# Prefetch hand-off from the input stage to the mixer (buffer order, queue and semaphores), and the matmul order of the expert gate and up projections

A Trainium2 kernel in raw Bass, reviewed for correctness before it was run.

## The reference

~~~python
import math
import jax, jax.numpy as jnp
from jax import lax
import numpy as np
D_MODEL = 1024
BATCH = 1
SEQ = 2048
DEPTH = 1
CTX_LEN = 256
GRID_W = 64
RMS_EPS = 1e-6
ROPE_BASE = 10000.0
GDN_HEADS = 4
GDN_DK = 128
GDN_DV = 128
GDN_QK_W = GDN_HEADS * GDN_DK
GDN_V_W = GDN_HEADS * GDN_DV
CONV_W = 5
CHUNK = 64
N_DIR = 2
FNET_GROUPS = 4
FNET_GROUP_CH = 64
FNET_W = FNET_GROUPS * FNET_GROUP_CH
NA_HEADS = 4
NA_DH = 64
NA_W = NA_HEADS * NA_DH
WIN_R = 8
WIN_C = 16
N_BRANCH = 3
N_EXPERTS = 16
EC_CAPACITY_FACTOR = 2
D_EXPERT = 1024
IN_SPLITS = (GDN_QK_W, GDN_QK_W, GDN_V_W, GDN_V_W, N_DIR * GDN_HEADS, N_DIR * GDN_HEADS,
             FNET_W, NA_W, NA_W, NA_W, N_BRANCH * D_MODEL)
N_IN = sum(IN_SPLITS)
kernel_name = 'hybrid_gdn_fnet_natten_ec_moe_dit'
def split_cols(p):
    idx = np.cumsum(IN_SPLITS)[:-1].tolist()
    return jnp.split(p, idx, axis=-1)
def rmsnorm(x, w):
    xf = x.astype(jnp.float32)
    y = xf * lax.rsqrt(jnp.mean(xf * xf, axis=-1, keepdims=True) + RMS_EPS)
    return (y * w.astype(jnp.float32)).astype(x.dtype)
def l2norm(x):
    xf = x.astype(jnp.float32)
    return (xf * lax.rsqrt(jnp.sum(xf * xf, axis=-1, keepdims=True) + RMS_EPS)).astype(x.dtype)
def axial_rope(x):
    b_, t_, h_, dh = x.shape
    nf = dh // 4
    inv = ROPE_BASE ** (-jnp.arange(nf, dtype=jnp.float32) / nf)
    t = jnp.arange(t_)
    pos = jnp.stack([t // GRID_W, t % GRID_W], axis=-1).astype(jnp.float32)
    ang = pos[:, :, None] * inv
    cos = jnp.cos(ang)[None, :, None]
    sin = jnp.sin(ang)[None, :, None]
    xr = x.astype(jnp.float32).reshape(b_, t_, h_, 2, 2, nf)
    x1, x2 = xr[..., 0, :], xr[..., 1, :]
    out = jnp.stack([x1 * cos - x2 * sin, x2 * cos + x1 * sin], axis=-2)
    return out.reshape(b_, t_, h_, dh).astype(x.dtype)
def short_conv(u, w):
    ch = u.shape[-1]
    return lax.conv_general_dilated(u, w[:, None, :].astype(u.dtype), window_strides=(1,),
                                    padding=[(CONV_W // 2, CONV_W // 2)],
                                    dimension_numbers=('NWC', 'WIO', 'NWC'), feature_group_count=ch)
def gdn_prep(q, k, v, a, b, conv_w, a_log, dt_bias, rotary):
    b_, t_, _ = q.shape
    qkv = jax.nn.silu(short_conv(jnp.concatenate([q, k, v], axis=-1), conv_w))
    q, k, v = jnp.split(qkv, [GDN_QK_W, 2 * GDN_QK_W], axis=-1)
    q = l2norm(q.reshape(b_, t_, GDN_HEADS, GDN_DK))
    k = l2norm(k.reshape(b_, t_, GDN_HEADS, GDN_DK))
    if rotary:
        q = axial_rope(q)
        k = axial_rope(k)
    q = q * (GDN_DK ** -0.5)
    v = v.reshape(b_, t_, GDN_HEADS, GDN_DV)
    a = a.reshape(b_, t_, N_DIR, GDN_HEADS).astype(jnp.float32)
    g = -jnp.exp(a_log.astype(jnp.float32)) * jax.nn.softplus(a + dt_bias.astype(jnp.float32))
    beta = jax.nn.sigmoid(b.reshape(b_, t_, N_DIR, GDN_HEADS).astype(jnp.float32))
    return q, k, v, g, beta
def gdn_chunked(q, k, v, g, beta, s0):
    f32 = jnp.float32
    b_, t_, h_, _ = q.shape
    dv = v.shape[-1]
    n = t_ // CHUNK
    def chunks(a):
        a = a.astype(f32).reshape(b_, n, CHUNK, h_, *a.shape[3:])
        return jnp.moveaxis(jnp.moveaxis(a, 1, 0), 3, 2)
    qc, kc, vc = chunks(q), chunks(k), chunks(v)
    gc = jnp.cumsum(chunks(g), axis=-1)
    bc = chunks(beta)
    kb = kc * bc[..., None]
    vb = vc * bc[..., None]
    tri = jnp.tril(jnp.ones((CHUNK, CHUNK), bool))
    strict = jnp.tril(jnp.ones((CHUNK, CHUNK), bool), -1)
    diff = gc[..., :, None] - gc[..., None, :]
    decay = jnp.where(tri, jnp.exp(jnp.where(tri, diff, 0.0)), 0.0)
    m = jnp.where(strict, jnp.einsum('nbhik,nbhjk->nbhij', kb, kc) * decay, 0.0)
    a_mat = m + jnp.eye(CHUNK, dtype=f32)
    rhs = jnp.concatenate([vb, kb * jnp.exp(gc)[..., None]], axis=-1)
    sol = lax.linalg.triangular_solve(a_mat, rhs, left_side=True, lower=True, unit_diagonal=True)
    u, w = sol[..., :dv], sol[..., dv:]
    qk = jnp.where(tri, jnp.einsum('nbhik,nbhjk->nbhij', qc, kc) * decay, 0.0)
    qg = qc * jnp.exp(gc)[..., None]
    kg = kc * jnp.exp(gc[..., -1:] - gc)[..., None]
    g_last = jnp.exp(gc[..., -1])
    def step(s, inp):
        qg_i, kg_i, u_i, w_i, qk_i, gl_i = inp
        v_new = u_i - jnp.einsum('bhck,bhkv->bhcv', w_i, s)
        o = jnp.einsum('bhck,bhkv->bhcv', qg_i, s) + jnp.einsum('bhij,bhjv->bhiv', qk_i, v_new)
        s = s * gl_i[..., None, None] + jnp.einsum('bhck,bhcv->bhkv', kg_i, v_new)
        return s, o
    s_fin, o = lax.scan(step, s0.astype(f32), (qg, kg, u, w, qk, g_last))
    o = jnp.swapaxes(jnp.moveaxis(o, 0, 1), 2, 3).reshape(b_, t_, h_, dv)
    return o.astype(v.dtype), s_fin
def gdn_bidir(q, k, v, g, beta, s0_fwd, s0_bwd):
    o_f, s_f = gdn_chunked(q, k, v, g[:, :, 0], beta[:, :, 0], s0_fwd)
    fl = lambda a: jnp.flip(a, axis=1)
    o_b, s_b = gdn_chunked(fl(q), fl(k), fl(v), fl(g[:, :, 1]), fl(beta[:, :, 1]), s0_bwd)
    return o_f + fl(o_b), s_f, s_b
def gdn_out(o, z, norm_w):
    b_, t_, _, _ = o.shape
    zh = z.reshape(b_, t_, GDN_HEADS, GDN_DV)
    return (rmsnorm(o, norm_w) * jax.nn.silu(zh)).reshape(b_, t_, GDN_V_W)
def fourier_mix(u):
    b_, t_, _ = u.shape
    ug = u.astype(jnp.float32).reshape(b_, t_, FNET_GROUPS, FNET_GROUP_CH)
    y = jnp.fft.fftn(ug, axes=(1, 3), norm='ortho').real
    return y.reshape(b_, t_, FNET_W).astype(u.dtype)
def na_latent(q, k, v, k_ctx, v_ctx, rpb):
    b_, t_, h_, dh = q.shape
    rows = t_ // GRID_W
    kr = min(WIN_R, rows)
    qg = q.reshape(b_, rows, GRID_W, h_, dh)
    kg = k.reshape(b_, rows, GRID_W, h_, dh)
    vg = v.reshape(b_, rows, GRID_W, h_, dh)
    r_ids = jnp.arange(rows)
    c_ids = jnp.arange(GRID_W)
    r_start = jnp.clip(r_ids - kr // 2, 0, rows - kr)
    c_start = jnp.clip(c_ids - WIN_C // 2, 0, GRID_W - WIN_C)
    col_idx = c_start[:, None] + jnp.arange(WIN_C)
    dc = col_idx - c_ids[:, None] + (WIN_C - 1)
    scale = dh ** -0.5
    n_loc = kr * WIN_C
    def row_block(r):
        rs = r_start[r]
        q_r = lax.dynamic_index_in_dim(qg, r, axis=1, keepdims=False)
        k_r = lax.dynamic_slice_in_dim(kg, rs, kr, axis=1)[:, :, col_idx]
        v_r = lax.dynamic_slice_in_dim(vg, rs, kr, axis=1)[:, :, col_idx]
        dr = rs + jnp.arange(kr) - r + (WIN_R - 1)
        bias = jnp.transpose(rpb[:, dr][:, :, dc], (0, 2, 1, 3))
        s_loc = jnp.einsum('bjhd,bajchd->bhjac', q_r, k_r).astype(jnp.float32) * scale + bias.astype(jnp.float32)
        s_ctx = jnp.einsum('bjhd,blhd->bhjl', q_r, k_ctx).astype(jnp.float32) * scale
        s = jnp.concatenate([s_loc.reshape(b_, h_, GRID_W, n_loc), s_ctx], axis=-1)
        p = jax.nn.softmax(s, axis=-1).astype(v.dtype)
        p_loc = p[..., :n_loc].reshape(b_, h_, GRID_W, kr, WIN_C)
        return (jnp.einsum('bhjac,bajchd->bjhd', p_loc, v_r)
                + jnp.einsum('bhjl,blhd->bjhd', p[..., n_loc:], v_ctx))
    o = lax.map(row_block, r_ids)
    return jnp.transpose(o, (1, 0, 2, 3, 4)).reshape(b_, t_, h_ * dh)
def na_context(q, k, v):
    b_, l_, h_, dh = q.shape
    s = jnp.einsum('blhd,bmhd->bhlm', q, k).astype(jnp.float32) * (dh ** -0.5)
    p = jax.nn.softmax(s, axis=-1).astype(v.dtype)
    return jnp.einsum('bhlm,bmhd->blhd', p, v).reshape(b_, l_, h_ * dh)
def merge(g_raw, oa, ob, oc, w_br_a, w_br_b, w_br_c, w_out):
    ga, gb, gc = jnp.split(jax.nn.sigmoid(g_raw), N_BRANCH, axis=-1)
    y = ga * (oa @ w_br_a) + gb * (ob @ w_br_b) + gc * (oc @ w_br_c)
    return y @ w_out
def mixer(h, hc, w_in, conv_w, a_log, dt_bias, gdn_norm_w, na_qn_w, na_kn_w, na_rpb,
          w_br_a, w_br_b, w_br_c, w_out, need_ctx):
    b_, t_, _ = h.shape
    lc = hc.shape[1]
    qa, ka, va, za, aa, ba, ub, qn, kn, vn, gr = split_cols(h @ w_in)
    qac, kac, vac, zac, aac, bac, ubc, qnc, knc, vnc, grc = split_cols(hc @ w_in)
    ql, kl, vl, gl, bl = gdn_prep(qa, ka, va, aa, ba, conv_w, a_log, dt_bias, True)
    qc_, kc_, vc_, gc_, bc_ = gdn_prep(qac, kac, vac, aac, bac, conv_w, a_log, dt_bias, False)
    zero = jnp.zeros((b_, GDN_HEADS, GDN_DK, GDN_DV), jnp.float32)
    o_ac, s_f, s_b = gdn_bidir(qc_, kc_, vc_, gc_, bc_, zero, zero)
    o_al, _, _ = gdn_bidir(ql, kl, vl, gl, bl, s_f, s_b)
    heads = lambda u: u.reshape(u.shape[0], u.shape[1], NA_HEADS, NA_DH)
    k_ctx = rmsnorm(heads(knc), na_kn_w)
    v_ctx = heads(vnc)
    o_cl = na_latent(rmsnorm(heads(qn), na_qn_w), rmsnorm(heads(kn), na_kn_w), heads(vn), k_ctx, v_ctx, na_rpb)
    y_lat = merge(gr, gdn_out(o_al, za, gdn_norm_w), fourier_mix(ub), o_cl, w_br_a, w_br_b, w_br_c, w_out)
    if not need_ctx:
        return y_lat, None
    o_cc = na_context(rmsnorm(heads(qnc), na_qn_w), k_ctx, v_ctx)
    y_ctx = merge(grc, gdn_out(o_ac, zac, gdn_norm_w), fourier_mix(ubc), o_cc, w_br_a, w_br_b, w_br_c, w_out)
    return y_lat, y_ctx
def expert_choice_ffn(h, w_router, w_gate, w_up, w_down):
    b_, t_, _ = h.shape
    cap = EC_CAPACITY_FACTOR * t_ // N_EXPERTS
    aff = jax.nn.softmax(jnp.einsum('btd,de->bte', h, w_router).astype(jnp.float32), axis=-1)
    top_aff, top_idx = lax.top_k(jnp.swapaxes(aff, 1, 2), cap)
    bidx = jnp.arange(b_)[:, None, None]
    xe = h[bidx, top_idx]
    hid = jax.nn.silu(jnp.einsum('becd,edf->becf', xe, w_gate)) * jnp.einsum('becd,edf->becf', xe, w_up)
    ye = jnp.einsum('becf,efd->becd', hid, w_down) * top_aff[..., None].astype(h.dtype)
    return jnp.zeros_like(h).at[bidx, top_idx].add(ye)
def setup_inputs(seed: int = 0) -> dict:
    key = jax.random.key(seed)
    ks = jax.random.split(key, 26)
    f32 = jnp.float32
    L, D = DEPTH, D_MODEL
    nrm = lambda k, shape, s: jax.random.normal(k, shape, f32) * s
    dt = jnp.exp(jax.random.uniform(ks[11], (L, N_DIR, GDN_HEADS), f32, math.log(1e-3), math.log(1e-1)))
    return {
        'x': nrm(ks[0], (BATCH, SEQ, D), 1.0),
        'c': nrm(ks[1], (BATCH, D), 1.0),
        'ctx': nrm(ks[2], (BATCH, CTX_LEN, D), 1.0),
        'c_ctx': nrm(ks[3], (D,), 1.0),
        'w_mod': nrm(ks[4], (L, D, 6 * D), 0.5 * D ** -0.5),
        'b_mod': nrm(ks[5], (L, 6 * D), 0.01),
        'norm1_w': 1.0 + nrm(ks[6], (L, D), 0.1),
        'norm2_w': 1.0 + nrm(ks[7], (L, D), 0.1),
        'w_in': nrm(ks[8], (L, D, N_IN), D ** -0.5),
        'conv_w': nrm(ks[9], (L, CONV_W, 2 * GDN_QK_W + GDN_V_W), CONV_W ** -0.5),
        'a_log': jnp.log(jax.random.uniform(ks[10], (L, N_DIR, GDN_HEADS), f32, 1.0, 16.0)),
        'dt_bias': dt + jnp.log(-jnp.expm1(-dt)),
        'gdn_norm_w': 1.0 + nrm(ks[12], (L, GDN_DV), 0.1),
        'na_qn_w': 1.0 + nrm(ks[13], (L, NA_DH), 0.1),
        'na_kn_w': 1.0 + nrm(ks[14], (L, NA_DH), 0.1),
        'na_rpb': nrm(ks[15], (L, NA_HEADS, 2 * WIN_R - 1, 2 * WIN_C - 1), 0.1),
        'w_br_a': nrm(ks[16], (L, GDN_V_W, D), GDN_V_W ** -0.5),
        'w_br_b': nrm(ks[17], (L, FNET_W, D), FNET_W ** -0.5),
        'w_br_c': nrm(ks[18], (L, NA_W, D), NA_W ** -0.5),
        'w_out': nrm(ks[19], (L, D, D), D ** -0.5),
        'w_router': nrm(ks[20], (L, D, N_EXPERTS), D ** -0.5),
        'w_e_gate': nrm(ks[21], (L, N_EXPERTS, D, D_EXPERT), D ** -0.5),
        'w_e_up': nrm(ks[22], (L, N_EXPERTS, D, D_EXPERT), D ** -0.5),
        'w_e_down': nrm(ks[23], (L, N_EXPERTS, D_EXPERT, D), D_EXPERT ** -0.5),
    }
def reference(x, c, ctx, c_ctx, w_mod, b_mod, norm1_w, norm2_w, w_in, conv_w, a_log, dt_bias, gdn_norm_w,
              na_qn_w, na_kn_w, na_rpb, w_br_a, w_br_b, w_br_c, w_out, w_router, w_e_gate, w_e_up, w_e_down):
    for i in range(DEPTH):
        last = i == DEPTH - 1
        mod = jax.nn.silu(c) @ w_mod[i] + b_mod[i]
        mod_c = jax.nn.silu(c_ctx) @ w_mod[i] + b_mod[i]
        sh1, sc1, gt1, sh2, sc2, gt2 = jnp.split(mod[:, None, :], 6, axis=-1)
        csh1, csc1, cgt1, csh2, csc2, cgt2 = jnp.split(mod_c[None, None, :], 6, axis=-1)
        h = rmsnorm(x, norm1_w[i]) * (1 + sc1) + sh1
        hc = rmsnorm(ctx, norm1_w[i]) * (1 + csc1) + csh1
        y, yc = mixer(h, hc, w_in[i], conv_w[i], a_log[i], dt_bias[i], gdn_norm_w[i], na_qn_w[i], na_kn_w[i],
                      na_rpb[i], w_br_a[i], w_br_b[i], w_br_c[i], w_out[i], not last)
        x = x + gt1 * y
        h2 = rmsnorm(x, norm2_w[i]) * (1 + sc2) + sh2
        x = x + gt2 * expert_choice_ffn(h2, w_router[i], w_e_gate[i], w_e_up[i], w_e_down[i])
        if not last:
            ctx = ctx + cgt1 * yc
            hc2 = rmsnorm(ctx, norm2_w[i]) * (1 + csc2) + csh2
            ctx = ctx + cgt2 * expert_choice_ffn(hc2, w_router[i], w_e_gate[i], w_e_up[i], w_e_down[i])
    return x
_drawn_inputs = setup_inputs
def setup_inputs(seed=0):
    import zlib
    import numpy as np
    out = dict(_drawn_inputs(seed))
    spreads = {}
    factors = {'ctx': 4.319,
     'b_mod': 6.684,
     'norm2_w': 3.073,
     'a_log': 4.632,
     'gdn_norm_w': 5.456,
     'na_qn_w': 8.0,
     'na_kn_w': 8.0,
     'na_rpb': 8.0}
    for name, (base, spread) in spreads.items():
        noise = np.random.default_rng([zlib.crc32(name.encode()), seed]).standard_normal(out[name].shape)
        drawn = base * np.exp(spread * noise) if base else spread * noise
        out[name] = __import__('jax').numpy.asarray(drawn.astype(out[name].dtype))
    for name, factor in factors.items():
        out[name] = (out[name] * factor).astype(out[name].dtype)
    return out
~~~

## The kernel before

This version passed the check below.

Parts that the change does not touch are left out, as marked.

~~~python
from collections import namedtuple
from contextlib import ExitStack
import numpy as np
import concourse.bass as bass
from concourse import mybir
F32 = mybir.dt.float32
U32 = mybir.dt.uint32
I32 = mybir.dt.int32
F32R = mybir.dt.float32r
ACT = mybir.ActivationFunctionType
ALU = mybir.AluOpType
AX_X = mybir.AxisListType.X
P = 128
D = 1024
KD = D // P
CTX = 256
SEQ = 2048
T = CTX + SEQ
NT = T // P
CT = CTX // P
LT = SEQ // P
POS = NT + CT
EPS = 1e-6
H = 4
DK = 128
CONV = 5
PAD = CONV // 2
CONVW = T + 3 * PAD
CONVO = CONVW - 2 * PAD
GRID = 64
WR, WC = 8, 16
ROWS = SEQ // GRID
DH = 64
HP = 2
FN = 256
E = 16
CAP = 2 * SEQ // E
FE = 1024
NF = FE // P
NW = 3 * NF
RAW, CUT = NW // 2, NF
LEAD = CUT - 1
BLOCKS = [(0, CTX)] + [(CTX + 512 * b, 512) for b in range(4)]
NEG = -1e30
HB = 256
NA = 4
LN_EXP = "natural_log_exp_and_others"
C_ID, C_ONE, C_BLK, C_ROT = 0, P, 2 * P, 3 * P
C_DIR = 4 * P
N_DIRT = 2
C_LEV = C_DIR + 2 * N_DIRT * P
N_LEV = 7
C_WIN = C_LEV + 2 * N_LEV * P
C_FLIP = C_WIN + GRID
C_W = C_FLIP + P
F_C4 = 0
F_N1 = F_C4 + FN
F_TW = F_N1 + 3 * P
F_K2 = F_TW + 2 * (SEQ // P)
F_W = F_K2 + 2 * P
K_SAME, K_PRE, K_BLK = 0, P, 2 * P
K_FOLD = 3 * P
K_SPR = K_FOLD + E // 2
K_HI = K_SPR + 16
K_LO = K_HI + 16
K_TOK = K_LO + 16
K_W = K_TOK + LT
# ... lines 68 to 77 left out
def sbuf(nc, c, name, shape, dt=F32):
    return c.enter_context(nc.sbuf_tensor("sb_" + name, shape, dt))
def psum(nc, c, name, shape=(P, 512), dt=F32):
    return c.enter_context(nc.psum_tensor(name, list(shape), dt))
def sems(nc, c, prefix, names):
    made = {n: nc.alloc_semaphore(prefix + "_" + n) for n in names.split()}
# ... lines 84 to 88 left out
BANKS = 3
NB = len(BLOCKS)
TG = [(j, min(4, NT - j)) for j in range(0, NT, 4)]
NG = len(TG)
NROT = NB - 1
def before(b):
    if b >= BANKS:
        return b - BANKS, 0
    return max(x for x in range(NB) if x % BANKS == b), 1
def windows(eng, window):
    for kind in range(3):
        window((0, kind), (0, kind - 1) if kind > 0 else None, (0, kind - 2) if kind > 1 else None)
    with eng.Fori(1, H) as h:
        for kind in range(3):
            window((h, kind), (h - (kind == 0), (kind + 2) % 3), (h - (kind < 2), (kind + 1) % 3))
    window(None, (H - 1, 2), (H - 1, 1))
    window(None, None, (H - 1, 2))
def delta_inputs(nc, g, consts, eps):
    with ExitStack() as c:
        w = g.ring
        raw = sbuf(nc, c, "raw", [P, 3, CONVW])
        cv = sbuf(nc, c, "cv", [P, CONVO])
        sl = sbuf(nc, c, "sl", [P, 3, T])
        tt = sbuf(nc, c, "turned", [P, NT, P])
        rs = sbuf(nc, c, "rsb", [P, T])
        rope = sbuf(nc, c, "ropeb", [P, 2, SEQ])
        tmp = sbuf(nc, c, "tmp", [P, 512])
        cw = sbuf(nc, c, "cw", [P, H, 3, CONV])
        cc = sbuf(nc, c, "cc", [P, KD, 2])
        cs = sbuf(nc, c, "cs", [P, KD, 2])
        bcol = sbuf(nc, c, "bcol", [P, 2 * KD])
        n1 = sbuf(nc, c, "n1", [P, KD])
        hT = sbuf(nc, c, "hT", [P, KD, T])[:]
        wrow, acc = (g.stage[:, at:at + 2 * 512].rearrange("p (u t) -> p u t", u=2) for at in (0, 2 * 512))
        flat_sl, flat_tt = sl[:].rearrange("p a t -> p (a t)"), tt[:].rearrange("p n c -> p (n c)")
        wcol = [flat_sl[:, i * 2 * D:(i + 1) * 2 * D] for i in range(3)] + [flat_tt[:, 0:2 * D], rs[:, 0:2 * D]]
        SLOTS = len(wcol)
        sqr = rope[:].rearrange("p a t -> p (a t)").rearrange("p (u k t) -> p u k t", u=2, k=4)
        cols = cv[0:2, 0:2 * D]
        ps = psum(nc, c, "p_ps", (P, BANKS, 512))
        pn = psum(nc, c, "pn_ps", (P, 2, 512))
        pr = psum(nc, c, "pr_ps")
        pt = psum(nc, c, "pt_ps", (P, 2, 512))
        swap = [(tmp[:], 0, 512), (consts[:, C_LEV:C_LEV + SEQ - 512], 512, SEQ - 512)]
        QP = P // 4
        s = sems(nc, c, "di", "w0 w1 w2 tab zero conv proj rawp cdone silu sq sum root rec nrm sw0 sw1 mul cos rot tr trc stq stk stv stt "
                 "wi0 wi1 wi2 cld small cst rest wc0 wc1 wc2 wc3 wc4 x0 x1 x2 x3 x4 eps sc used rowe colt mod nsq nadd nsumh nln nrs nmul ha hd hst "
                 "wr0 wr1 part scaled as0 as1 zblk zev")
        s_w = [s.w0, s.w1, s.w2]
# ... lines 138 to 142 left out
        KH = KD // 2
        nrs = acc
        s_st = [s.stq, s.stk]
        FULL = 3 * H
        zstage = [raw[:, u, 0:SEQ] for u in range(2)]
        dst = (g.q_d, g.k_d, g.kt_d, g.vt_d)
        with nc.Block() as block:
            @block.sync
            def _(sp):
# ... lines 152 to 172 left out
                sp.dma_start(consts[:, C_WIN:C_W], g.consts[:, C_WIN:C_W]).then_inc(s.rest, 16)
                sp.wait_ge(s.nsumh, 2 * NB)
                sp.dma_start(rope[:], g.rope).then_inc(s.tab, 16)
                for b, (t0, wd) in enumerate(BLOCKS):
                    sp.wait_ge(s.ha, KH * (b + 1))
                    sp.wait_ge(s.hd, KH * (b + 1))
                    sp.dma_start(g.h_d[:, :, t0:t0 + wd], hT[:, :, t0:t0 + wd]).then_inc(s.hst, 16)
                def store(h, tensor, src, sem):
                    sp.dma_start(tensor[0:NT, :, h].rearrange("n p c -> p n c"), src).then_inc(sem, 16)
                    sp.dma_start(tensor[NT:POS, :, h].rearrange("n p c -> p n c"), src[:, 0:CT]).then_inc(sem, 16)
                def swap_pairs(r, kind):
                    sp.wait_ge(s.nrm, r + 1)
                    for (to, at, wd), sem in zip(swap, s_sw):
                        for q in range(4):
                            sp.dma_start(to[q * QP:(q + 1) * QP], sl[(q ^ 1) * QP:((q ^ 1) + 1) * QP, kind, CTX + at:CTX + at + wd]).then_inc(sem, 16)
                def stores(h):
                    for kind in range(2):
                        swap_pairs(2 * h + kind, kind)
                        sp.wait_ge(s.rot, 2 * (2 * h + kind + 1))
                        store(h, dst[kind], sl[:, kind].rearrange("p (n c) -> p n c", c=P), s_st[kind])
                    for kind in range(2):
                        sp.wait_ge(s.trc, NG * (2 * h + kind + 1))
                        store(h, dst[2 + kind], tt[:], s.stt)
                with nc.sync.Fori(0, H) as h:
                    stores(h)
                sp.dma_start(consts[:, C_LEV:C_WIN], g.consts[:, C_LEV:C_WIN]).then_inc(s.rest, 16)
                for u in range(2):
                    sp.wait_ge(s.zev, NROT * (u + 1))
                    sp.dma_start(g.z_d[u], zstage[u]).then_inc(g.link.z, 16)
                sp.wait_ge(s.hst, 16 * NB)
                for u in range(2):
                    sp.wait_ge(s_as[u], 16 * 4)
                for half, sem in enumerate((g.link.h0, g.link.h1)):
                    sp.dma_start(g.stage[:, half * KH * HB:(half + 1) * KH * HB].rearrange("p (k t) -> p k t", k=KH),
                                 g.h_d[:, half * KH:(half + 1) * KH, CTX:CTX + HB]).then_inc(sem, 16)
                for sem, n in ((s.stq, 32 * H), (s.stk, 32 * H), (s.stt, 64 * H), (s.hst, 16 * NB), (s.rest, 48)):
                    sp.wait_ge(sem, n)
            @block.gpsimd
            def _(pool):
                def add_squares(b):
                    wd = BLOCKS[b][1]
                    for j in range(2):
                        pool.wait_ge(s.nsq, 2 * b + j + 1)
                        nc.gpsimd.tensor_tensor(sqr[:, j, 0:2, 0:wd], sqr[:, j, 0:2, 0:wd], sqr[:, j, 2:4, 0:wd],
                                                ALU.add).then_inc(s.nadd, 1)
                def load_row(i):
                    k, at = i % KD, i // KD * 512
                    pool.dma_start(wrow[:, i % 2], g.w_mod_row[at // (2 * D) * KD + k][:, at % (2 * D):at % (2 * D) + 512]).then_inc(s_wr[i % 2], 16)
                def row_part(i):
                    k, j = i % KD, i // KD
                    dst = acc[:, j % 2]
                    pool.wait_ge(s_wr[i % 2], 16 * (i // 2 + 1))
                    if k == 0:
                        if j < 2:
                            pool.wait_ge(s.nmul, 2 * NB)
                        if j >= 2:
                            pool.wait_ge(s_as[j % 2], 16 * (j // 2))
                        nc.gpsimd.tensor_scalar(dst, wrow[:, i % 2], cs[:, k, 0:1], None, ALU.mult).then_inc(s.part, 1)
                    else:
# ... lines 232 to 238 left out
                    if k == KD - 1:
                        pool.dma_start(g.rowp_d[:, j * 512:(j + 1) * 512], dst).then_inc(s_as[j % 2], 16)
                ROWP = 8 * KD
                for b in range(NB):
                    add_squares(b)
                tiles = [(h, kind) for h in range(H - 1) for kind in range(3)]
                load_row(0)
                load_row(1)
                done = 0
                for n, (h, kind) in enumerate(tiles):
                    pool.wait_ge(s.proj, NB * (3 * h + kind + 1))
                    pool.dma_start(w[:, kind], g.w_ch[kind * H + h + 1]).then_inc(s_w[kind], 16)
                    for i in range(ROWP * n // len(tiles), ROWP * (n + 1) // len(tiles)):
                        row_part(i)
                for n in range(4):
                    if n < 3:
                        pool.wait_ge(s.proj, NB * (FULL - 2 + n))
                    else:
                        pool.wait_ge(s.zblk, NROT)
                    pool.dma_start(w[:, n % 3], g.w_ch[12 + n]).then_inc(g.rings[n % 3], 16)
                for u in range(2):
                    pool.wait_ge(s_as[u], 16 * 4)
            @block.tensor
            def _(pe):
                def project(h, kind, b):
                    t = 3 * h + kind
                    t0, wd = BLOCKS[b]
                    if b == 0 and isinstance(h, int):
                        pe.wait_ge(s_wi[kind], 16)
                    elif b == 0:
                        pe.wait_ge(s_w[kind], 16 * h)
                    bb, back = before(b)
                    pe.wait_ge(s.rawp, NB * (t + 1 - back) + bb + 1)
                    if isinstance(t, int) and t == 0:
                        pe.wait_ge(s.ha, KH * (b + 1))
                        pe.wait_ge(s.hd, KH * (b + 1))
                    for k in range(KD):
                        last = nc.tensor.matmul(ps[:, b % BANKS, 0:wd], w[:, kind, k], hT[:, k, t0:t0 + wd],
                                                start=(k == 0), stop=(k == KD - 1))
                    last.then_inc(s.proj, 1)
                def sums(h, kind):
                    r = 2 * h + kind
                    pe.wait_ge(s.sq, r + 1)
                    for b, (t0, wd) in enumerate(BLOCKS):
                        wait(pe, s.root, NB * r + max(b - 1, 0))
                        nc.tensor.matmul(pn[:, b % 2, 0:wd], g.ones, cv[:, t0:t0 + wd], start=True, stop=True).then_inc(s.sum, 1)
                def transpose(h, kind):
                    m = 2 * h + kind - 1
# ... lines 287 to 290 left out
                    for j, (n0, cnt) in enumerate(TG):
                        wait(pe, s.trc, NG * m + max(j - 1, 0))
                        for i in range(cnt):
                            last = nc.tensor.transpose(pt[:, j % 2, i * P:(i + 1) * P],
# ... lines 295 to 318 left out
                def gate_tile(u, b):
# ... lines 320 to 323 left out
                    if n < BANKS:
                        pe.wait_ge(s.rawp, NB * (FULL + 1))
                    else:
                        pe.wait_ge(s.zev, n - BANKS + 1)
# ... lines 328 to 359 left out
            def _(act):
# ... lines 361 to 363 left out
                def squares(b):
                    t0, wd = BLOCKS[b]
                    act.wait_ge(s_x[b], 16)
                    for j in range(2):
                        wait(act, s.nsumh, 2 * (b - 1) + j + 1)
                        nc.scalar.activation(sqr[:, j, :, 0:wd], hT[:, j * KH:(j + 1) * KH, t0:t0 + wd], ACT.Square).then_inc(s.nsq, 1)
                def inverse_root(b):
                    t0, wd = BLOCKS[b]
# ... lines 372 to 476 left out
            def _(dve):
# ... lines 478 to 519 left out
                def norm(h, kind):
                    dve.wait_ge(s.rec, 2 * h + kind + 1)
                    nc.vector.scalar_tensor_tensor(sl[:, kind], rs[:], DK ** -0.5 if kind == 0 else 1.0, sl[:, kind],
                                                   ALU.mult, ALU.mult).then_inc(s.nrm, 1)
                def rotate(h, kind):
                    r = 2 * h + kind
                    for sem in s_sw:
                        dve.wait_ge(sem, 64 * (r + 1))
                    for to, at, wd in swap:
                        nc.vector.tensor_tensor(to, to, rope[:, 1, at:at + wd], ALU.mult).then_inc(s.mul, 1)
                    nc.vector.tensor_tensor(sl[:, kind, CTX:T], sl[:, kind, CTX:T], rope[:, 0], ALU.mult).then_inc(s.cos, 1)
                    dve.wait_ge(s.mul, 2 * (r + 1))
                    dve.wait_ge(s.cos, r + 1)
# ... lines 533 to 546 left out
def mixer(nc, g):
    ZF = 2
    NZ = H - ZF
    NBA = SEQ // HB
    CHB = HB // P
    KH = KD // 2
    ORDER = [14, 15, 20, 21, 16, 17, 18, 19]
    LAT = [CTX + HB * b for b in range(NBA)]
    FIRST = [(t0, range(NA)) for t0 in LAT]
    SECOND = [(0, (2, 3))] + [(t0, range(NA)) for t0 in LAT]
    ALL = FIRST + SECOND
    ENDS = [sum(len(x) for _, x in ALL[:j + 1]) for j in range(len(ALL))]
    TILES = ENDS[-1]
    ITEMS = TILES - ENDS[NBA - 1]
    NORMED = [(t0, n) for t0, x in SECOND for n in x]
# ... lines 562 to 564 left out
    UNITS = ROWS * HP
    LOC = WR * GRID
    KEYS = LOC + CTX
    KT = KEYS // P
    first_in, last_in = WR // 4, (ROWS - WR // 2) // 2
    N1, N2 = P, SEQ // P
    LO = P // N2
    HI = N1 // LO
    CH = N2 // 2
    NQ = HI // 2
    NROW = 8
# ... lines 576 to 603 left out
    with ExitStack() as c:
        vb = sbuf(nc, c, "vb", [P, NT, 2 * P])
        area = sbuf(nc, c, "area", [P, 4224])
        ft = sbuf(nc, c, "ft", [P, F_W])
        qb = sbuf(nc, c, "qb", [P, 2, 2 * GRID])
        ob = sbuf(nc, c, "ao", [P, 2, P])
        oc = sbuf(nc, c, "aoT", [P, 2, HP, GRID])
        mx = sbuf(nc, c, "mx", [P, 2, 4])
        nw = sbuf(nc, c, "nw", [P, 2])
        par = sbuf(nc, c, "par", [P, 2, 8])
        with ExitStack() as until:
            hx = sbuf(nc, until, "hx", [P, 2, 2, KD, HB], F32R)
            wb = [sbuf(nc, until, f"wy_{part}", [P, NA, KD * P], F32R) for part in ("high", "low")]
            wk = [sbuf(nc, until, f"wk_{part}", [P, KD * (2 * P + 16)], F32R) for part in ("high", "low")]
        free = sbuf(nc, c, "free", [P, 16384])
        v1 = sbuf(nc, c, "v1", [P, LT - 1, 2 * P])
        bank = psum(nc, c, "mix_ps", (P, 8, 512))
        sm = sems(nc, c, "mi", "wt wh wl th tl hh hl blk ev z0 z1 tok vcp acp sq sum root rec nrm v")
        sd = sems(nc, c, "de", "par ea ay beta own sum ex tr row st")
        sa = sems(nc, c, "at", "pad z rp sk bt0 qb sc cx add mx nm ex rc tp ptd pta o oe ot ote st0 st1")
        sf = sems(nc, c, "fo", "ft pa ae pz m zz zst0 zst1 re py ye pq qe st rp rb n2 rsum row n2m")
        s_z = [sm.z0, sm.z1]
        s_st, s_zst = [sa.st0, sa.st1], [sf.zst0, sf.zst1]
        s_h = [g.link.h0, g.link.h1]
        w = g.ring
        wt = area[:, 0:2176]
        zst = area[:, 2176:2176 + 2 * NZ * HB].rearrange("p (s u t) -> p s u t", s=2, u=NZ)
        sq, rs = (area[:, at:at + 2 * 512].rearrange("p (u t) -> p u t", u=2) for at in (2176, 3200))
        hs = [g.stage[:, half * KH * HB:(half + 1) * KH * HB].rearrange("p (k t) -> p k t", k=KH) for half in range(2)]
        def weight(n):
            return [x[:, n % NA] for x in (g.first if n < NA else wb)]
        def normed(i):
            t0, n = NORMED[i]
            if n < 2:
                return g.qn[:, n, t0 - CTX:t0 - CTX + HB], 0
            return g.kn[:, n - 2, t0:t0 + HB], 1
        rpad = area[0:H * 15, 3200:3200 + 127]
        x, y, t, acc, bet = (area[:, n * NT * 8:(n + 1) * NT * 8].rearrange("p (n h) -> p n h", h=8) for n in range(5))
        gdf = area[:, 720:720 + 2 * POS * H].rearrange("p (d n h) -> p d n h", d=2, h=H)
# ... lines 643 to 648 left out
        FREE = free[:]
# ... lines 650 to 669 left out
        with nc.Block() as block:
            @block.sync
            def _(sp):
                def load_h(j):
                    t0 = ALL[j][0]
                    for half in range(2):
                        sp.wait_ge(sm.hl, 2 * (j - 1) + half + 1)
                        sp.dma_start(hs[half], g.h_d[:, half * KH:(half + 1) * KH, t0:t0 + HB]).then_inc(s_h[half], 16)
                load_h(1)
                sp.dma_start(wt, g.w_tok.rearrange("p k c -> p (k c)")).then_inc(sm.wt, 16)
                sp.dma_start(nw[:], g.na_norm).then_inc(sm.wt, 16)
                load_h(2)
                sp.wait_ge(sa.z, 1)
# ... lines 683 to 687 left out
                for j in range(4, len(ALL)):
                    load_h(j)
                sp.wait_ge(sm.vcp, NT)
                sp.wait_ge(sm.blk, TILES)
                sp.dma_start(v1[0:GRID], vb[GRID:P, CT:NT - 1]).then_inc(sm.v, 16)
                sp.dma_start(v1[GRID:P], vb[0:GRID, CT + 1:NT]).then_inc(sm.v, 16)
                sp.wait_ge(sm.nrm, ITEMS)
                sp.wait_ge(sa.sk, 16)
                for h in range(H):
# ... lines 697 to 727 left out
            def _(pool):
# ... lines 729 to 731 left out
                for n in range(NZ, len(ORDER)):
                    wait(pool, sm.wl, n - 2)
                    pool.dma_start(w[:, (n + ZF) % 3], g.w_ch[ORDER[n]]).then_inc(g.rings[(n + ZF) % 3], 16)
                for j in range(NBA):
                    pool.wait_ge(sm.ev, NA * j + NZ)
# ... lines 737 to 743 left out
                def body(i, k):
                    U = 4 * i + k
# ... lines 746 to 754 left out
            def _(pe):
# ... lines 756 to 899 left out
                pe.wait_ge(sf.ft, 16)
                pe.wait_ge(sm.ev, TILES)
                channels(0)
                norm_sum(ITEMS - 1)
# ... lines 904 to 906 left out
                pe.wait_ge(sf.ae, N2)
                pe.wait_ge(sm.root, ITEMS)
                for q in range(CH):
                    positions(q)
                    if q == 1:
                        decay_turn()
                    if q >= CH // 2:
                        row_sum(2 * q - CH)
                        row_sum(2 * q - CH + 1)
                pe.wait_ge(sm.nrm, ITEMS)
                scores(0, 0)
                scores(0, 1)
                pe.wait_ge(sm.v, 32)
                pe.wait_ge(sm.vcp, NT)
                pe.wait_ge(sf.row, NROW)
                units(nc.tensor, body)
# ... lines 923 to 932 left out
            def _(act):
                a = nc.scalar.activation
                def root(i):
                    act.wait_ge(sm.sum, i + 1)
                    wait(act, sm.nrm, i - 1)
                    a(rs[:, i % 2, 0:HB], pn[:, 0:HB], ACT.Sqrt, bias=g.eps[:, 0:1], scale=1.0 / DH).then_inc(sm.root, 1)
                def square(i, done):
                    act.wait_ge(sm.ev, done)
                    wait(act, sm.sum, i - 1)
                    a(sq[:, i % 2, 0:HB], normed(i)[0], ACT.Square).then_inc(sm.sq, 1)
                def high_weight(n):
                    act.wait_ge(g.rings[(n + ZF) % 3], 16 * ((n + ZF) // 3 + 1))
                    a(weight(n)[0], w[:, (n + ZF) % 3].rearrange("p k c -> p (k c)"), ACT.Copy).then_inc(sm.wh, 1)
                def high_rows(j, half):
                    if j >= 2:
                        act.wait_ge(sm.blk, ENDS[j - 2])
                    act.wait_ge(s_h[half], 16 * (j + 1))
                    a(hx[:, j % 2, 0, half * KH:(half + 1) * KH], hs[half], ACT.Copy).then_inc(sm.hh, 1)
                def high_tokens():
                    act.wait_ge(sm.wt, 32)
                    a(wk[0][:], wt, ACT.Copy).then_inc(sm.th, 1)
                def evict(j, t, n):
                    t0 = ALL[j][0]
                    m = ENDS[j] - len(ALL[j][1]) + t
                    act.wait_ge(sm.blk, m + 1)
                    if j < NBA and n < NZ:
                        wait(act, (sm.z0, sm.z1)[j % 2], 16 * (j // 2))
                        a(zst[:, j % 2, n], ps[:, n, 0:HB], ACT.Silu).then_inc(sm.ev, 1)
                    elif j < NBA:
                        a(g.uT[:, n - NZ, t0 - CTX:t0 - CTX + HB], ps[:, n, 0:HB], ACT.Copy).then_inc(sm.ev, 1)
                    else:
                        a(normed(m - ENDS[NBA - 1])[0], ps[:, n, 0:HB], ACT.Copy).then_inc(sm.ev, 1)
                def copy_tokens(j):
                    for c0 in range(CHB):
                        i = ALL[j][0] // P + c0
                        act.wait_ge(sm.tok, i + 1)
                        a(vb[:, i], ptok[:, i % 2, 0:2 * P], ACT.Copy).then_inc(sm.vcp, 1)
                        a(g.ab[:, i], ptok[:, i % 2, 2 * P:2 * P + 16], ACT.Copy).then_inc(sm.acp, 1)
                def copy_channels(n):
                    act.wait_ge(sf.pa, n + 1)
# ... lines 973 to 977 left out
                def context(i, k):
                    U, u = 4 * i + k, k % 2
                    act.wait_ge(sa.sc, U + 1)
                    wait(act, sa.ex, U - 1)
                    a(sb[:, u, LOC:KEYS], cx[:, u, 0:CTX], ACT.Copy).then_inc(sa.cx, 1)
                def exps(i, k):
                    U, u = 4 * i + k, k % 2
# ... lines 985 to 1004 left out
                        half = slice(e * DH, (e + 1) * DH)
                        a(oc[half, odd, hp], pot[half, half], ACT.Copy).then_inc(sa.ote, 1)
                def body(i, k):
                    copy_pt(i, k)
                    if not late(i, k, 2):
                        context(*ahead(i, k, 2))
                    if not early(i, k, 1):
                        out_t(*back(i, k, 1))
                    out(i, k)
                    if not late(i, k, 2):
                        exps(*ahead(i, k, 2))
                def copy_inner(q):
                    act.wait_ge(sf.py, q + 1)
                    wait(act, sf.pq, q - 1)
                    a(yf[:, q % 2], pa[:, q % 2], ACT.Copy).then_inc(sf.ye, 1)
                act.wait_ge(g.link.z, 16 * ZF)
                high_rows(0, 0)
                high_weight(0)
                high_rows(0, 1)
                for n in range(1, NA):
                    high_weight(n)
                item = 0
                for j, (_, ns) in enumerate(ALL):
                    if j + 1 < len(ALL):
                        for half in range(2):
                            high_rows(j + 1, half)
                    if j < NA:
                        high_weight(NA + j)
                    if j == NA:
                        high_tokens()
                    if j == NBA:
                        for sem in (sm.z0, sm.z1):
                            act.wait_ge(sem, 16 * NBA // 2)
                    if j >= NBA:
                        copy_tokens(j)
                    if j == len(ALL) - 1:
                        act.wait_ge(sm.acp, NT)
                        a(bet, g.ab[:, :, 8:16], ACT.Sigmoid).then_inc(sd.beta, 1)
                        act.wait_ge(sd.par, 32)
                        a(par[:, 0], par[:, 0], ACT.Exp).then_inc(sd.ea, 1)
                        act.wait_ge(sd.own, 2)
                        a(y, y, ACT.Exp, scale=-1.0).then_inc(sd.ay, 1)
# ... lines 1047 to 1057 left out
                for n in range(1, N2):
                    copy_channels(n)
                act.wait_ge(sd.sum, 1)
                for d in range(2):
                    for j, (to, func) in enumerate(((g.gsums[:, d], ACT.Copy), (g.esb[:, d], ACT.Exp))):
# ... lines 1063 to 1078 left out
            def _(dve):
                v = nc.vector
                own = Steps(dve, sd.own)
                def decays():
                    dve.wait_ge(sd.par, 32)
                    dve.wait_ge(sm.acp, NT)
                    own.done(v.tensor_tensor(x, g.ab[:, :, 0:8], par[:, 1:2].broadcast_to([P, NT, 8]), ALU.add))
                    own.settle()
# ... lines 1087 to 1126 left out
                def low_weight(n):
                    dve.wait_ge(sm.wh, n + 1)
                    high, low = weight(n)
                    v.tensor_tensor(low, w[:, (n + ZF) % 3].rearrange("p k c -> p (k c)"), high, ALU.subtract).then_inc(sm.wl, 1)
                def low_rows(j, half):
                    dve.wait_ge(sm.hh, 2 * j + half + 1)
                    ks = slice(half * KH, (half + 1) * KH)
                    v.tensor_tensor(hx[:, j % 2, 1, ks], hs[half], hx[:, j % 2, 0, ks], ALU.subtract).then_inc(sm.hl, 1)
                def low_tokens():
                    dve.wait_ge(sm.th, 1)
                    v.tensor_tensor(wk[1][:], wt, wk[0][:], ALU.subtract).then_inc(sm.tl, 1)
                def norm(i):
                    view, which = normed(i)
# ... lines 1140 to 1222 left out
def delta_rule(nc, g):
    STEPS = NT
    LEVELS = range(1, N_LEV)
    NL = N_LEV - 1
    NV = NL - 1
    LOADS = 5 * 16
    HALF = P // 2
    ROWS2 = [slice(0, HALF), slice(HALF, P)]
    with ExitStack() as c:
# ... lines 1232 to 1246 left out
        SPLIT = KD // 4
# ... lines 1248 to 1814 left out
def merge(nc, g):
    NBK = SEQ // 512
    BT = 512 // P
    NBR = 3
    NC = NBR + 1
    WB = NBR
    BRANCH = [(0, H), (H, H + 2), (H + 2, KD)]
# ... lines 1822 to 2304 left out
def choose(nc, g):
    HT = LT // 2
    NS = CAP // P
    SUB = 16
    TOP = 29
    HE = E // 2
    with ExitStack() as c:
# ... lines 2312 to 2325 left out
        QS = [(h, j) for h in range(2) for j in (0, HT // 2)]
# ... lines 2327 to 2472 left out
def experts(nc, g):
    HALF = CAP // P
    TURN = 5
    with ExitStack() as c:
# ... lines 2477 to 2492 left out
        with nc.Block() as block:
            @block.sync
            def _(sp):
                def load(e, n):
                    sp.wait_ge(s.wl, NW * e + n - RAW + 1)
                    sp.dma_start(w[:, n % RAW], g.w_ex[e, n]).then_inc(s_w[n % RAW], 16)
                sp.wait_ge(s_ga[0], 32)
# ... lines 2500 to 2536 left out
            @block.tensor
            def _(pe):
                def turn(e, u):
                    pe.wait_ge(s_ga[u], 32 * ((e - u) // 2) + 32 if isinstance(e, int) else e * 16 + (2 - u) * 16)
                    wait(pe, s.yb, 4 * (e - 1) if not isinstance(e, int) or e > 1 else 0)
                    for a in range(HALF):
                        for q in range(2):
                            for j in range(4):
                                k = 4 * q + j
                                last = nc.tensor.transpose(py[a][q][:, j * P:(j + 1) * P], xe[:, a, k * P:(k + 1) * P], g.ident)
                            last.then_inc(s.tr, 1)
                def expert(e, u, last_one):
                    pe.wait_ge(s.xl, 4 * e + 4)
                    for f in range(NF):
                        for n, bank, free in ((2 * f, pg[f % 2], s.gsum), (2 * f + 1, pu[f % 2], s.usum)):
                            pe.wait_ge(s.wl, NW * e + n + 1)
                            pe.wait_ge(free, NF * e + f + 1)
                            for k in range(KD):
                                high, low = (x[:, n % CUT, k * P:(k + 1) * P] for x in (wh, wl))
                                both = xe_parts[:, u, k].rearrange("p a t -> p (a t)")
                                if k > 0:
                                    nc.tensor.matmul(bank[:, 0:CAP], low, xh[:, u, k], start=False, stop=False)
                                last = nc.tensor.matmul(bank[:], high, both, start=(k == 0), stop=(k == KD - 1))
                                if k == 0:
                                    nc.tensor.matmul(bank[:, 0:CAP], low, xh[:, u, k], start=False, stop=False)
                            last.then_inc(s.used, 1)
                        if f == TURN and not last_one:
                            turn(e + 1, 1 - u)
                    if not last_one:
                        pe.wait_ge(s.xl, 4 * e + 8)
                    else:
                        pe.wait_ge(s.yb, 4 * e)
                    def down(f, a):
                        n = 2 * NF + f
                        high, low = (x[:, f, a * P:(a + 1) * P] for x in (hh, hl))
                        for lhs, rhs in ((high, wh), (high, wl), (low, wh)):
                            for q in range(2):
                                last = nc.tensor.matmul(py[a][q][:], lhs, rhs[:, n % CUT, q * 512:(q + 1) * 512],
                                                        start=(f == 0 and lhs is high and rhs is wh),
                                                        stop=(f == NF - 1 and lhs is low))
                        return last
                    for f in range(NF):
                        pe.wait_ge(s.wl, NW * e + 2 * NF + f + 1)
                        pe.wait_ge(s.hl, NF * e + f + 1)
                        for a in range(1 if last_one else HALF):
                            last = down(f, a)
# ... lines 2583 to 2595 left out
            def _(act):
                def high_rows(e, u):
                    for a in range(HALF):
                        for q in range(2):
                            act.wait_ge(s.tr, 4 * e + 2 * a + q + 1)
                            nc.scalar.activation(xh[:, u, 4 * q:4 * q + 4, a * P:(a + 1) * P],
                                                 py[a][q][:].rearrange("p (k t) -> p k t", k=4), ACT.Copy).then_inc(s.xh, 1)
                def high_chunk(e, n):
                    act.wait_ge(s_w[n % RAW], 32 * e + 16 * (n // RAW + 1))
                    if not isinstance(e, int) or NW * e + n >= CUT:
                        act.wait_ge(s.used, NW * e + n - CUT + 1)
                    nc.scalar.activation(wh[:, n % CUT], w[:, n % RAW], ACT.Copy).then_inc(s.wh, 1)
                def expert(e, u, last_one):
                    for f in range(NF):
# ... lines 2610 to 2612 left out
                        act.wait_ge(s.hid, NF * e + f + 1)
                        nc.scalar.activation(hh[:, f], hid[:, f % 2], ACT.Copy).then_inc(s.hh, 1)
                        high_chunk(e, 2 * f + 1 + LEAD)
                        if f == TURN and not last_one:
# ... lines 2617 to 2628 left out
            def _(dve):
# ... lines 2630 to 2638 left out
                def low_rows(e, u):
# ... lines 2640 to 2642 left out
                    for a in range(HALF):
                        for q in range(2):
                            dve.wait_ge(s.xh, 4 * e + 2 * a + q + 1)
                            at = (slice(None), u, slice(4 * q, 4 * q + 4), slice(a * P, (a + 1) * P))
                            v.tensor_tensor(xl[at], py[a][q][:].rearrange("p (k t) -> p k t", k=4), xh[at], ALU.subtract).then_inc(s.xl, 1)
                def low_chunk(e, n):
                    dve.wait_ge(s.wh, NW * e + n + 1)
                    v.tensor_tensor(wl[:, n % CUT], w[:, n % RAW], wh[:, n % CUT], ALU.subtract).then_inc(s.wl, 1)
                def expert(i, u, last_one):
                    e = 2 * i + u
                    for f in range(NF):
                        dve.wait_ge(s.used, NW * e + 2 * f + 1)
                        v.tensor_reduce(sg[:, f % 2], pg[f % 2][:].rearrange("p (a t) -> p t a", a=2), AX_X, ALU.add).then_inc(s.gsum, 1)
                        dve.wait_ge(s.used, NW * e + 2 * f + 2)
                        v.tensor_reduce(su[:, f % 2], pu[f % 2][:].rearrange("p (a t) -> p t a", a=2), AX_X, ALU.add).then_inc(s.usum, 1)
                        dve.wait_ge(s.usum, NF * e + f + 1 + 2)
                        dve.wait_ge(s.sig, NF * e + f + 1)
                        if not isinstance(i, int) or e > 0 or f > 1:
                            dve.wait_ge(s.hh, NF * e + f - 1)
                        v.tensor_tensor(hid[:, f % 2], sg[:, f % 2], su[:, f % 2], ALU.mult).then_inc(s.hid, 1)
                        low_chunk(e, 2 * f + LEAD)
                        dve.wait_ge(s.hh, NF * e + f + 1)
                        v.tensor_tensor(hl[:, f], hid[:, f % 2], hh[:, f], ALU.subtract).then_inc(s.hl, 1)
                        low_chunk(e, 2 * f + 1 + LEAD)
                        if f == TURN and not last_one:
# ... lines 2668 to 2762 left out
def layouts(i):
# ... lines 2764 to 2773 left out
    out = {
# ... lines 2775 to 2786 left out
        "na_norm": np.stack([np.tile(i["na_qn_w"][0], 2), np.tile(i["na_kn_w"][0], 2)], axis=-1),
# ... lines 2788 to 2803 left out
SCRATCH = {
# ... lines 2805 to 2869 left out
def kernel(**inputs):
# ... lines 2871 to 2874 left out
    tensors = {n[3:]: nc.dram_tensor(n, a.shape, mybir.dt.from_np(a.dtype), kind="ExternalInput").ap() for n, a in arrays.items()}
    tensors.update({n: nc.dram_tensor(n, list(shape), F32).ap() for n, shape in SCRATCH.items()})
    tensors["out"] = nc.dram_tensor("out", (SEQ, D), F32, kind="ExternalOutput").ap()
# ... lines 2878 to 2882 left out
~~~

## The change

The change shortens two waits. The first latent rows of `h` for the mixer are now loaded by the gpsimd queue rather than behind the `z` stores on the sync queue. `raw`, which those stores still read, moves to the end of the input stage's SBUF so that the mixer can start before they finish. In the experts, the tensor engine runs all high-part matmuls of a weight chunk as soon as the high part exists, then the low-part matmuls, so the subtraction that makes the low part overlaps with matmul work.

~~~diff
--- before.py
+++ after.py
@@ -105,9 +105,8 @@
     window(None, None, (H - 1, 2))
 def delta_inputs(nc, g, consts, eps):
     with ExitStack() as c:
         w = g.ring
-        raw = sbuf(nc, c, "raw", [P, 3, CONVW])
         cv = sbuf(nc, c, "cv", [P, CONVO])
         sl = sbuf(nc, c, "sl", [P, 3, T])
         tt = sbuf(nc, c, "turned", [P, NT, P])
         rs = sbuf(nc, c, "rsb", [P, T])
@@ -118,8 +117,9 @@
         cs = sbuf(nc, c, "cs", [P, KD, 2])
         bcol = sbuf(nc, c, "bcol", [P, 2 * KD])
         n1 = sbuf(nc, c, "n1", [P, KD])
         hT = sbuf(nc, c, "hT", [P, KD, T])[:]
+        raw = sbuf(nc, c, "raw", [P, 3, CONVW])
         wrow, acc = (g.stage[:, at:at + 2 * 512].rearrange("p (u t) -> p u t", u=2) for at in (0, 2 * 512))
         flat_sl, flat_tt = sl[:].rearrange("p a t -> p (a t)"), tt[:].rearrange("p n c -> p (n c)")
         wcol = [flat_sl[:, i * 2 * D:(i + 1) * 2 * D] for i in range(3)] + [flat_tt[:, 0:2 * D], rs[:, 0:2 * D]]
         SLOTS = len(wcol)
@@ -198,14 +198,8 @@
                 sp.dma_start(consts[:, C_LEV:C_WIN], g.consts[:, C_LEV:C_WIN]).then_inc(s.rest, 16)
                 for u in range(2):
                     sp.wait_ge(s.zev, NROT * (u + 1))
                     sp.dma_start(g.z_d[u], zstage[u]).then_inc(g.link.z, 16)
-                sp.wait_ge(s.hst, 16 * NB)
-                for u in range(2):
-                    sp.wait_ge(s_as[u], 16 * 4)
-                for half, sem in enumerate((g.link.h0, g.link.h1)):
-                    sp.dma_start(g.stage[:, half * KH * HB:(half + 1) * KH * HB].rearrange("p (k t) -> p k t", k=KH),
-                                 g.h_d[:, half * KH:(half + 1) * KH, CTX:CTX + HB]).then_inc(sem, 16)
                 for sem, n in ((s.stq, 32 * H), (s.stk, 32 * H), (s.stt, 64 * H), (s.hst, 16 * NB), (s.rest, 48)):
                     sp.wait_ge(sem, n)
             @block.gpsimd
             def _(pool):
@@ -255,10 +249,15 @@
                         pool.wait_ge(s.proj, NB * (FULL - 2 + n))
                     else:
                         pool.wait_ge(s.zblk, NROT)
                     pool.dma_start(w[:, n % 3], g.w_ch[12 + n]).then_inc(g.rings[n % 3], 16)
-                for u in range(2):
-                    pool.wait_ge(s_as[u], 16 * 4)
+                    if n == 2:
+                        for u in range(2):
+                            pool.wait_ge(s_as[u], 16 * 4)
+                        pool.wait_ge(s.hst, 16 * NB)
+                        for half, sem in enumerate((g.link.h0, g.link.h1)):
+                            pool.dma_start(g.stage[:, half * KH * HB:(half + 1) * KH * HB].rearrange("p (k t) -> p k t", k=KH),
+                                           g.h_d[:, half * KH:(half + 1) * KH, CTX:CTX + HB]).then_inc(sem, 16)
             @block.tensor
             def _(pe):
                 def project(h, kind, b):
                     t = 3 * h + kind
@@ -617,15 +616,15 @@
             wk = [sbuf(nc, until, f"wk_{part}", [P, KD * (2 * P + 16)], F32R) for part in ("high", "low")]
         free = sbuf(nc, c, "free", [P, 16384])
         v1 = sbuf(nc, c, "v1", [P, LT - 1, 2 * P])
         bank = psum(nc, c, "mix_ps", (P, 8, 512))
-        sm = sems(nc, c, "mi", "wt wh wl th tl hh hl blk ev z0 z1 tok vcp acp sq sum root rec nrm v")
+        sm = sems(nc, c, "mi", "wt h0 h1 wh wl th tl hh hl blk ev z0 z1 tok vcp acp sq sum root rec nrm v")
         sd = sems(nc, c, "de", "par ea ay beta own sum ex tr row st")
         sa = sems(nc, c, "at", "pad z rp sk bt0 qb sc cx add mx nm ex rc tp ptd pta o oe ot ote st0 st1")
         sf = sems(nc, c, "fo", "ft pa ae pz m zz zst0 zst1 re py ye pq qe st rp rb n2 rsum row n2m")
         s_z = [sm.z0, sm.z1]
         s_st, s_zst = [sa.st0, sa.st1], [sf.zst0, sf.zst1]
-        s_h = [g.link.h0, g.link.h1]
+        s_h, s_first = [sm.h0, sm.h1], [g.link.h0, g.link.h1]
         w = g.ring
         wt = area[:, 0:2176]
         zst = area[:, 2176:2176 + 2 * NZ * HB].rearrange("p (s u t) -> p s u t", s=2, u=NZ)
         sq, rs = (area[:, at:at + 2 * 512].rearrange("p (u t) -> p u t", u=2) for at in (2176, 3200))
@@ -945,9 +944,9 @@
                     a(weight(n)[0], w[:, (n + ZF) % 3].rearrange("p k c -> p (k c)"), ACT.Copy).then_inc(sm.wh, 1)
                 def high_rows(j, half):
                     if j >= 2:
                         act.wait_ge(sm.blk, ENDS[j - 2])
-                    act.wait_ge(s_h[half], 16 * (j + 1))
+                    act.wait_ge(s_h[half] if j else s_first[half], 16 * max(j, 1))
                     a(hx[:, j % 2, 0, half * KH:(half + 1) * KH], hs[half], ACT.Copy).then_inc(sm.hh, 1)
                 def high_tokens():
                     act.wait_ge(sm.wt, 32)
                     a(wk[0][:], wt, ACT.Copy).then_inc(sm.th, 1)
@@ -1016,9 +1015,8 @@
                 def copy_inner(q):
                     act.wait_ge(sf.py, q + 1)
                     wait(act, sf.pq, q - 1)
                     a(yf[:, q % 2], pa[:, q % 2], ACT.Copy).then_inc(sf.ye, 1)
-                act.wait_ge(g.link.z, 16 * ZF)
                 high_rows(0, 0)
                 high_weight(0)
                 high_rows(0, 1)
                 for n in range(1, NA):
@@ -1027,8 +1025,10 @@
                 for j, (_, ns) in enumerate(ALL):
                     if j + 1 < len(ALL):
                         for half in range(2):
                             high_rows(j + 1, half)
+                    if j == 0:
+                        act.wait_ge(g.link.z, 16 * ZF)
                     if j < NA:
                         high_weight(NA + j)
                     if j == NA:
                         high_tokens()
@@ -2548,18 +2548,17 @@
                 def expert(e, u, last_one):
                     pe.wait_ge(s.xl, 4 * e + 4)
                     for f in range(NF):
                         for n, bank, free in ((2 * f, pg[f % 2], s.gsum), (2 * f + 1, pu[f % 2], s.usum)):
-                            pe.wait_ge(s.wl, NW * e + n + 1)
+                            pe.wait_ge(s.wh, NW * e + n + 1)
                             pe.wait_ge(free, NF * e + f + 1)
                             for k in range(KD):
-                                high, low = (x[:, n % CUT, k * P:(k + 1) * P] for x in (wh, wl))
                                 both = xe_parts[:, u, k].rearrange("p a t -> p (a t)")
-                                if k > 0:
-                                    nc.tensor.matmul(bank[:, 0:CAP], low, xh[:, u, k], start=False, stop=False)
-                                last = nc.tensor.matmul(bank[:], high, both, start=(k == 0), stop=(k == KD - 1))
-                                if k == 0:
-                                    nc.tensor.matmul(bank[:, 0:CAP], low, xh[:, u, k], start=False, stop=False)
+                                nc.tensor.matmul(bank[:], wh[:, n % CUT, k * P:(k + 1) * P], both, start=(k == 0), stop=False)
+                            pe.wait_ge(s.wl, NW * e + n + 1)
+                            for k in range(KD):
+                                last = nc.tensor.matmul(bank[:, 0:CAP], wl[:, n % CUT, k * P:(k + 1) * P], xh[:, u, k],
+                                                        start=False, stop=(k == KD - 1))
                             last.then_inc(s.used, 1)
                         if f == TURN and not last_one:
                             turn(e + 1, 1 - u)
                     if not last_one:
~~~

## The check

The check is the build for the chip, then a run in the instruction-level simulator with its race detector on. The run must end, and the outputs must be finite and agree with the reference within bounds. The ways it can end:

A. it passes
B. a data race: two accesses to the same memory (SBUF, PSUM or DRAM) that nothing orders, a PSUM bank conflict among them
C. a semaphore race: a wait that different increments can meet, or an increment or clear that is not ordered with a wait and can change what the wait sees
D. deadlock or hang: instructions wait on each other for ever, whether the build finds the cycle, the simulator stops, or the run times out
E. NaN or inf turns up in an output or on the way
F. wrong values: finite, but they differ from the reference by more than the check allows
G. a read of memory that was never written or still holds another tile's data, or an access out of bounds
H. the build refuses the kernel: no space, an operand or instruction that the hardware rules do not allow, or a check of the builder such as low-precision accumulation
I. the chip stops the program with an error

## The review, before the run

**Moved `raw` against the mixer's early writes (largest memory risk).** The `z` stores read `zstage`, which is `raw`, and are still in flight when the mixer starts. The only guard is `act.wait_ge(g.link.z, 16 * ZF)`, now placed in trip j == 0 just before `high_weight(NA + j)`.
- In floats per partition, the buffers ahead of `raw` are cv 2306, sl 6912, tt 2304, rs 2304, rope 4096, tmp 512, about 116 of small ones, and hT 18432. So `raw` covers about 36982 to 43912 from the stage's base.
- The mixer's locals are vb 4608, area 4224, about 1722 of small ones, hx 8192, wb 2 × 4096 and wk 2 × 2176, 31290 in all. hx ends at 18746 and high wb at 22842.
- `g.uT`, `g.qn`, `g.kn` and `g.ab` need about 13088 floats. They do not fit beside the input stage, so they should sit in front of the mixer's locals. `g.first` must share space for the mixer to fit.
- The roughly 53248-float usable space, less consts, ring and stage (8128), bounds that prefix at about 13830. hx then ends near 32600, below `raw`.
- `raw` therefore meets only wb, wk, and later `free` and `v1`. wb and wk are first written by ACT after the wait, or by DVE through `sm.wh` or `sm.th`. `free` and `v1` come later still.
- The writes that now precede the wait, among them those to `g.first`, hx, `g.stage`, `nw` and possibly area, are all below `raw`.
- The allocations before `g.first` are not shown, so this rests on capacity arithmetic.

**Stage load on gpsimd.** `wrow` and `acc` fill the same 2048 floats.
- Pool waits `s_as[u]` for 16*4. Eight row blocks give four stores per parity, so this is the full total, and the final stores follow the last row product.
- `s.hst` at 16*NB is the total of the `h_d` stores, so the DRAM read follows the write.
- Sync issues those stores before its head loop and never waits for these loads. No cycle appears.
- The next ring load is only delayed. Ring counts stay 32, 16, 16.

**Split semaphores.** `link.h0` and `link.h1` receive one 16 each, and j = 0 waits `16 * max(0, 1)` = 16. `load_h(j)` for j ≥ 1 brings `sm.h0` and `sm.h1` to 16*j, which is what `high_rows(j)` waits for. Each reload waits on `sm.hl`, after ACT and DVE have read that half. Each semaphore now belongs to one queue. The two extra semaphores should be harmless if each stage releases its set.

**Expert weights.** PE waits `s.wh` at NW*e+n+1 before reading `wh`, then `s.wl` at the same count before reading `wl`. `s.used` rises on the last low matmul, after every read of both slots. `high_chunk` waits `used` at n-CUT+1 before overwriting `wh`. `low_chunk` waits `wh`, so the old `wl` is protected too. PE needs no later chunk to finish the present one.

**Expert PSUM.** The first high matmul covers all 512 columns with start=True. Seven more add over the full bank, then eight low ones add to columns 0:256. No second start clears the written bits, and every column is written. The products are the same, only summed in another order. DVE reads after `s.used`, and matmuls complete in order. The `free` wait before the first matmul is kept.

**Least trusted place.** Columns 256:512 never receive a matmul with stop=True; the old order ended each group on the full bank. The Trainium skill's PSUM page says `last_mm` has no observable effect and that start acts on the whole 2 KiB bank. A checker that follows groups by bank sees the final stop. One that follows them by element could object to the DVE read or to the next start. Nothing shown indicates such a check.

**Other.** The input stage's total allocation is unchanged apart from padding, and no visible slice depends on adjacent buffers. `z_d` is still complete before the mixer ends.

Chances: A 78%, B 7%, C 2%, D 3%, E 1%, F 2%, G 2%, H 4%, I 1%.

Forecast: A

## The result

The version passed the check. It also gave the right result on a Trainium2 chip.

## Which parts matter

Each of these was run through the same check:

- the change without its part at lines 1031 to 2561 (from `if j < NA:`) of the kernel before: passed the check

## Why

The run shows that the whole change passes the check and gives the right result on a Trainium2 chip. The reasons below come from reading the code, except where a run is named.

**The hand-off of `g.stage`.** The gpsimd queue now fills it, after `pool.wait_ge(s_as[u], 16 * 4)` and `pool.wait_ge(s.hst, 16 * NB)`. `acc` lies in the same memory, and its eight row blocks send four stores per parity, so 64 is the full count. The five `h_d` stores give `s.hst` 80, so the DRAM read follows every write. Sync sends those stores before its head loop, and no printed line of its input-stage program waits for these loads. A lower `s_as` count would let the load be issued while a row block is still being stored (not run).

**The split semaphores.** `high_rows(0, half)` waits for 16 on `g.link.h0` or `g.link.h1`, which that load raises once. For j from 1 to 16, `load_h(j)` has raised `sm.h0` and `sm.h1` to 16*j, if `load_h(3)` stands in the lines left out, and `16 * max(j, 1)` asks for exactly that.

Keeping `16 * (j + 1)` on the new semaphores would hang at j = 1. In code order, sync issues `load_h(1)` and stops in `load_h(2)` at `sp.wait_ge(sm.hl, 2 * (j - 1) + half + 1)`, which asks for 3. ACT stops in `high_rows(1, 0)`, asking for 32 where 16 has arrived. `sm.hl` reaches 3 only after that copy (not run).

**The moved `raw` and the later `z` wait.** The `z` stores read `raw` and may be in flight when the mixer starts. ACT now does `high_rows(0)`, the first four `high_weight` calls and `high_rows(1)` before `act.wait_ge(g.link.z, 16 * ZF)`. Those calls write `hx` and `g.first`. By the review's arithmetic, `hx` ends near 32600 and `raw` starts near 36982. Before the change `raw` was the first of the stage's buffers, at about 0 to 6930, where the same arithmetic would put the tensors in front of the mixer's locals rather than `hx`; which early write it could have met there is not printed.

The wait itself is not shown to be needed. The left-out part covers both its insertion before `if j < NA:` and the expert change. Without that part, the old wait is gone and no new one replaces it, so no printed line waits on `g.link.z`; that version passed too. Either `raw` meets no early mixer write, or another line orders the two, or the detector did not see the conflict. The runs do not choose among these.

**Expert matmuls.** PE waits `s.wh` to read `wh`, and then `pe.wait_ge(s.wl, NW * e + n + 1)` before it reads `wl`. `last.then_inc(s.used, 1)` sits on the final low matmul, so both slots are free when `high_chunk` sees `used`, and `low_chunk` follows `s.wh`. Moving the increment to the high loop would let ACT refill the `wh` slot and DVE then rewrite the `wl` slot that the low loop still needs, and would let DVE reduce the bank before the low sums are in (not run).

**PSUM.** Only k = 0 of the high loop has `start=True`, and it covers all 512 columns. The eight low matmuls add to columns 0 to 255. A second start there would clear the bank's written bits and lose sums (not run). Columns 256 to 511 now never receive a `stop=True`. The Trainium skill's PSUM page says the flag for the last matmul has no observable effect, and the full version passed in the simulator and on the chip.

**What the runs separate.** The version with the old matmul order, which also lacks the later `z` wait, passed, so the other buffer, queue and semaphore edits do not depend on the new order. The new order was not run without them. Addresses and the left-out lines stay unchecked.

## On a chip

The simulator pass alone is no proof for the chip about the `z` stores and the mixer's first writes; this rests on the code. The run on a Trainium2 chip also gave the right result, though one right result does not prove that the `z` stores are ordered under every timing.

## The review in hindsight

The forecast was right. The steps that decided it were the full counts on the new stage load, the match between `16 * max(j, 1)` and the loads each semaphore receives, and the expert order: `s.wh`, then `s.wl`, with `s.used` on the last low matmul. The missing stop on columns 256 to 511 was called the least trusted place, and the full version passed with it.

One step claims too much: "The only guard is `act.wait_ge(g.link.z, 16 * ZF)`". The run without the part from line 1031 on also drops the inserted wait, and it passed. So the wait is not shown to be what keeps the full version clean.

The memory account was also looser than its own numbers. With the stated bound of 13830 floats for the prefix, the high half of `wb` ends near 36672, which is below the start of `raw` near 36982. The first possible meeting is then the low half of `wb`, which DVE writes in `low_weight`, and after it `wk`. The review listed `wb` whole and left this unsaid, though it did say that the placement rested on capacity arithmetic.

## What to carry to other kernels

When a load moves to another queue and gets its own semaphore, recount each wait from the increments that semaphore now receives, and confirm that the new queue waits for the full count of everything that used the target memory. When an accumulation is reordered, check that it has a single start, on its first matmul in the bank, and that the release comes after the last read of every operand; the Trainium skill's PSUM page says that a second start in the same bank and quadrant clears an open group's bits, so that group's next matmul without a start overwrites its sum with no error. A wait that looks essential may not be what keeps a version clean: a run with it left out can pass, so do not call it the only guard while lines or addresses are unseen, and do not drop it on that evidence either.
